# A change to a kernel

A Trainium2 kernel in raw Bass. Each change is traced through the code before it is run; then its result is given, and at the end why.

## The inputs

From the reference program:

~~~python
D_MODEL = 1024
BATCH = 1
SEQ = 512
DEPTH = 1
HEAD_DIM = 64
A_HEADS = 8
A_KV_HEADS = 2
A_WINDOW = 128
B_HEADS = 8
B_KV_GROUPS = 2
CMP_BLOCK = 32
CMP_STRIDE = 16
CMP_HIDDEN = 256
SLC_BLOCK = 64
SLC_TOPK = 16
NSA_WINDOW = 512
NUM_BUCKETS = 32
MAX_DISTANCE = 128
D_FF = 2816
CONV_WIDTH = 3
Q_BLOCK = 128
EPS = 1e-6
NEG = -1e30
BIG = 1e30
A_Q_DIM = A_HEADS * HEAD_DIM
A_KV_DIM = A_KV_HEADS * HEAD_DIM
B_Q_DIM = B_HEADS * HEAD_DIM
B_KV_DIM = B_KV_GROUPS * HEAD_DIM
B_GATE_DIM = 3 * B_HEADS
IN_SPLITS = (A_Q_DIM, A_KV_DIM, A_KV_DIM, B_Q_DIM, B_KV_DIM, B_KV_DIM, B_KV_DIM, B_KV_DIM, B_KV_DIM, B_KV_DIM, B_GATE_DIM, D_MODEL, D_MODEL)
IN_DIM = sum(IN_SPLITS)
IN_OFFSETS = tuple(int(o) for o in np.cumsum(IN_SPLITS)[:-1])
MEM_TOKENS = 256
ROPE_THETA = 10000.0
RMS_EPS = 1e-6
NEG_INF = -1e30
MLA_HEADS = 8
Q_LORA = 256
KV_LORA = 128
MLA_NOPE = 64
MLA_ROPE = 32
MLA_QK = MLA_NOPE + MLA_ROPE
MLA_V = 64
MLA_W = MLA_HEADS * MLA_V
DIFF_HEADS = 4
DIFF_D = 32
def setup_inputs(seed=0):
    out = dict(first_inputs(seed))
    for name, value in second_inputs(seed + 1).items():
        if name != "x":
            out[name + "_2"] = value
    return out
def setup_inputs(seed=0):
    import zlib
    import numpy as np
    out = dict(_drawn_inputs(seed))
    spreads = {}
    factors = {'norm_mix': 8.0,
     'attn_sinks': 8.0,
     'cmp_pos_k': 8.0,
     'norm_ffn': 3.42,
     'conv_b': 6.588,
     'norm_g_2': 8.0,
     'mla_q_norm_g_2': 8.0,
     'mla_kv_norm_g_2': 8.0,
     'mla_qn_g_2': 8.0,
     'mla_kn_g_2': 8.0,
     'diff_qn_g_2': 8.0,
     'diff_kn_g_2': 8.0,
     'diff_lambda_2': 3.683,
     'diff_subln_g_2': 8.0,
     'mem_norm_g_2': 8.0,
     'mem_qn_g_2': 8.0,
     'mem_kn_g_2': 8.0}
    for name, (base, spread) in spreads.items():
        noise = np.random.default_rng([zlib.crc32(name.encode()), seed]).standard_normal(out[name].shape)
        drawn = base * np.exp(spread * noise) if base else spread * noise
        out[name] = __import__('jax').numpy.asarray(drawn.astype(out[name].dtype))
    for name, factor in factors.items():
        out[name] = (out[name] * factor).astype(out[name].dtype)
    return out
~~~

## The kernel

This version passes the check below. Parts that the changes do not touch are left out, as marked.

~~~python
import math
import numpy as np
import concourse.bass as bass
from concourse import mybir
F = mybir.dt.float32
R = mybir.dt.float32r
I32 = mybir.dt.int32
ALU = mybir.AluOpType
ACT = mybir.ActivationFunctionType
AX = mybir.AxisListType
P = 128
SEQ = 512
NT = SEQ // P
# ... lines 14 to 23 left out
EPS = 1e-6
# ... lines 25 to 29 left out
def fills(i):
    return FILL.get(i, []) + TAIL.get(i, [])
# ... lines 32 to 53 left out
for _n, _c in [("g_mix", 8), ("g_ffn", 8), ("g_final", 8), ("g_2", 8), ("g_mem", 8), ("g_q2", 2),
               ("g_kv2", 1), ("subln", 1), ("pos_k", 32), ("pos_v", 32), ("qn_t", 1), ("kn_t", 1), ("conv", 4 * 2 * NF)]:
# ... lines 56 to 65 left out
class Chain:
    def __init__(self, eng, sem):
        self.eng, self.sem, self.n = eng, sem, 0
    def link(self, ins):
        self.n += 1
        ins.then_inc(self.sem, 1)
        self.eng.wait_ge(self.sem, self.n)
def build(nc, t, out):
    from contextlib import ExitStack
    ctx = ExitStack()
    with ctx:
        def sb(name, shape, dt=F):
            return ctx.enter_context(nc.sbuf_tensor(name, shape, dt))
        def sem(name):
            return ctx.enter_context(nc.semaphore(name))
# ... lines 81 to 89 left out
        PB = sb("PB", [P, 7 * SEQ])
        TRI = sb("TRI", [P, SEQ])
        IDN = sb("IDN", [P, P])
        ONE = sb("ONE", [P, P])
        BONE = sb("BONE", [P, P])
# ... lines 95 to 102 left out
        SS = sb("SS", [P, 64])
# ... lines 104 to 107 left out
        PS = ctx.enter_context(nc.psum_tensor("PS", [P, 8, SEQ], F))
# ... lines 109 to 117 left out
        YT, YSQ = PB[:, 5 * SEQ:6 * SEQ], PB[:, 6 * SEQ:7 * SEQ]
        W2 = YT.rearrange("p (w h n) -> p w h n", w=2, h=2)
# ... lines 120 to 129 left out
        def col(name, j=0):
            return CL[:, COL[name] + j:COL[name] + j + 1]
        def row(name, n):
            return RW[:, ROW[name]:ROW[name] + n]
        ld_x = [sem(f"ld_x{j}") for j in range(4)]
        ld_cols, ld_small, ld_mem, ld_bias = sem("ld_cols"), sem("ld_small"), sem("ld_mem"), [sem("ld_bias0"), sem("ld_bias1")]
        ld_oh, ld_tbl, ld_cmp, st_rows, ld_w2 = sem("ld_oh"), sem("ld_tbl"), sem("ld_cmp"), sem("st_rows"), sem("ld_w2")
        raw_loaded = [sem("raw_loaded0"), sem("raw_loaded1")]
        split_hi, split_lo, unit_used = sem("split_hi"), sem("split_lo"), sem("unit_used")
        consts, dve_step, act_step = sem("consts"), sem("dve_step"), sem("act_step")
        n_sq, n_acc, n_tot, n_rin, n_rstd, n_hi, n_lo, scaled = [sem("norm_" + s) for s in
            ("sq", "acc", "tot", "rin", "rstd", "hi", "lo", "scaled")]
        SCALED = dict(proj=0, merge=11, ffn=19, z=19 + 2 * NF)
        ga_done, ga_sig, ua_half, ua_done, ld_xr = [sem(s) for s in ("ga_done", "ga_sig", "ua_half", "ua_done", "ld_xr")]
        spread, mem_sq = sem("spread"), sem("mem_sq")
        mem_hi, mem_lo = sem("mem_hi"), sem("mem_lo")
        mla_sq = sem("mla_sq")
        oh_mm, oh_ev, tbl_ready = sem("oh_mm"), sem("oh_ev"), sem("tbl_ready")
        ang_ready = sem("ang_ready")
        sin_ready = sem("sin_ready")
        proj_hi, proj_out = sem("proj_hi"), sem("proj_out")
        wide = sem("wide")
        late_hi, late_lo = sem("late_hi"), sem("late_lo")
        v_hi, v_lo = sem("v_hi"), sem("v_lo")
        cb_built, cb_hi, cb_lo = sem("cb_built"), sem("cb_hi"), sem("cb_lo")
        gelu_done, gelu_t, gelu_copied, cmp_mm, cmp_hi, cmp_lo = [sem(s) for s in
            ("gelu_done", "gelu_t", "gelu_copied", "cmp_mm", "cmp_hi", "cmp_lo")]
        merge_act, merge_dve = sem("merge_act"), sem("merge_dve")
        x1_done, x2_done = sem("x1_done"), sem("x2_done")
        ffn_act, ffn_dve = sem("ffn_act"), sem("ffn_dve")
        h_tok, h_sq, h_v, h_rin, h_rs, h_nrm, h_tr, h_hi, h_lo = [sem("head_" + s) for s in
            ("tok", "sq", "v", "rin", "rs", "nrm", "tr", "hi", "lo")]
        z_done, lam_sum, lam_exp, vm_hi, vm_lo = [sem(s) for s in ("z_done", "lam_sum", "lam_exp", "vm_hi", "vm_lo")]
        y_out, stored = sem("y_out"), sem("stored")
        diag = sem("diag")
# ... lines 165 to 172 stand in the diff
        WITH_CMP = dict(spans=CAUSAL["spans"] + [(0, 32)] * 4,
                        place=CAUSAL["place"] + [(2, 256 + 32 * q_) for q_ in range(4)], groups=[[1, 4, 5, 6, 7], [0, 2], [3]])
        WINDOW = dict(spans=[(0, 128), (0, 256), (128, 256), (256, 256)],
                      place=[(0, 0), (0, 128), (1, 0), (1, 256)], groups=[[0, 1], [2, 3]])
        MEMORY = dict(spans=[(0, 256)] * 4, place=[(0, 0), (0, 256), (1, 0), (1, 256)], groups=[[0, 1], [2, 3]])
        V_AT = 11
        PT_AB = (14, 18)
        KC = 0
        K_AT = {8: (8, 23), 9: (9, 8), 10: (10, 23)}
        LATE_K = 6
        def key_raw(tile):
            return FX[64 * (tile - 9):64 * (tile - 9) + 64, 5, :]
        CB = (18, 14)
        def turned_slot(name, m):
            if name != "ab":
                return GROUP[name][1][m["n"] % 2]
            return PT_AB[m["i"] % 2] if m["i"] else 18
# ... lines 190 to 198 left out
        for y, (blk, r, g) in enumerate(heads):
            rows = slice(g * DH, g * DH + DH)
            base = dict(qs=part(g, 4 * blk + r), y=y, rows=rows, ytile=4 * blk + r, bank=6 + y % 2, bias=y, h=4 * g + r, scale=DH ** -0.5)
            if blk == 0:
                ab.append(dict(base, kind="bias", ks=[part(w, K_AT[8][g]) for w in (0, 1)], v=[vtok(w, 0) for w in (0, 1)],
                               nkb=4, kb=window_kb, b0=[128, 0, 0, 0], sink=True, first=True, last=True, **WINDOW))
            else:
                for b, tile in ((1, 9), (2, 10)):
                    ab.append(dict(base, kind="bias", ks=[part(w, K_AT[tile][g]) for w in (0, 1)],
                                   v=[vtok(w, b) for w in (0, 1)], nkb=4, kb=causal_kb,
                                   b0=[384 - 128 * q_ for q_ in range(4)], gate=12 * g + 3 * r + b,
                                   first=b == 1, last=b == 2, **(WITH_CMP if b == 1 else CAUSAL)))
# ... lines 211 to 213 left out
        dm = []
        for h in range(4):
            for m in range(2):
# ... lines 217 to 219 left out
                dm.append(dict(kind="bias", h=h, q=[part(w, DQ + h // 2)[rows] for w in (0, 1)],
# ... lines 221 to 224 left out
                               bank=6 + h % 2, first=m == 1, last=m == 1, mode=("hold", "sub")[m], diff=True, **CAUSAL))
        for h in range(4):
# ... lines 227 to 229 left out
            dm.append(dict(kind="bias", b0=[0, 0, 0, 0], h=h, q=[part(w, MQ + h // 2)[rows] for w in (0, 1)],
# ... lines 231 to 233 left out
                           ytile=Y_DM + 2 + h // 2, ztile=6 + h // 2, bank=6 + h % 2, first=True, last=True, **MEMORY))
        dm = [m for n, h in DM_ORDER for m in (dm[2 * h:2 * h + 2] if n == "diff" else dm[8 + h:9 + h])]
        for n, m in enumerate([m for m in dm if m["last"]]):
            m["y"], m["bank"] = n, 6 + n % 2
        mla = []
        for h in range(NH):
            lv = [cat(w, LV, 4).rearrange("p (t n) -> p t n", t=NT) for w in (0, 1)]
            mla.append(dict(kind="bias", q=[part(w, LQ + h)[0:96] for w in (0, 1)],
# ... lines 242 to 245 left out
                            bank=6 + h % 2, first=True, last=True, **CAUSAL))
        for maps in (ab, dm, mla):
            n = ng = nt = 0
            s_bank, t_bank = {}, {}
            for i, m in enumerate(maps):
                m["g0"], m["t0"] = ng, nt
                m["s_free"], m["t_free"] = [], []
                for g, qs in enumerate(m["groups"]):
                    b = m["place"][qs[0]][0]
                    m["s_free"].append(s_bank.get(b))
                    ng += 1
                    s_bank[b] = ("biased", ng)
                    if m.get("mode") != "hold":
                        m["t_free"].append(t_bank.get(b))
                        nt += 1
                        t_bank[b] = nt
                m["g1"], m["t1"] = ng, nt
                m["n0"] = m["t0"] - max(0, i - 8) if maps is ab else m["t0"]
                m["i"], m["prev"] = i, maps[i - 1]
                m["prev2"] = maps[i - 2]["t1"] if i >= 2 else 0
                if m.get("mode") != "hold":
                    n += 1
                m["n"] = n
                if maps is mla or maps is dm and not m.get("diff"):
                    m["yf"] = 1 + len([n for n in maps[:i] if "yf" in n])
                at, m["p"] = 0, []
                for k0, nk in m["spans"]:
                    m["p"].append(at)
                    at += nk
        for m in dm + mla:
            m["pack"] = True
        GROUP = {"ab": (ab, PT_AB), "dm": (dm, PT_DM), "mla": (mla, PT_L)}
        def diff_tile(maps, i):
# ... lines 279 to 285 stand in the diff
            if q >= 4:
                return YT[:, (m["i"] % 2) * P + 32 * (q - 4):(m["i"] % 2) * P + 32 * (q - 3)]
            return prob(m)[:, m["p"][q]:m["p"][q] + m["spans"][q][1]]
        def prob_cmp(m):
            return YT[:, (m["i"] % 2) * P:(m["i"] % 2 + 1) * P]
        def turned_cmp(m):
            return FX[:, 1, (m["i"] % 2) * P:(m["i"] % 2 + 1) * P]
        def v_cmp(q):
            return FX[:, 0, q * P:(q + 1) * P]
        def bias_of(m, q):
            if q >= 4:
                return BCMP[:, m["h"], 56 - 8 * q:88 - 8 * q]
            return bias_row(m)[:, m["b0"][q]:m["b0"][q] + m["spans"][q][1]]
        def bias_row(m):
            if "bias" in m:
                return FX[:, 2 + m["bias"] % 2, :]
            return TRI[:, :]
# ... lines 303 to 308 left out
        HEADS = [
# ... lines 310 to 313 left out
            dict(nt=4, n=416, parts=[(0, 1, 256), (256, 1, 128)], rope=None, kr=True,
                 turn=[(0, 128), (128, 128), (256, 128)], tiles=[*CQ, CKV], rt=R_TWO,
                 gain=[col("g_q2", 0), col("g_q2", 1), col("g_kv2", 0)]),
# ... lines 317 to 363 left out
        def gain_at(name, i, s):
            return col(name, 2 * i + s) if isinstance(i, int) else CL[:, bass.ds(2 * i + (s + COL[name]), 1)]
# ... lines 366 to 370 left out
        def _(sp):
# ... lines 372 to 378 left out
            for c in range(2, UNIT["wout"] + 1):
# ... lines 380 to 384 left out
                elif c < UNIT["ua"]:
                    kind, n = GC[c - UNIT["gc"]]
                    src = w[17 + n] if kind == "cmp" else w[25 + 3 * n]
                elif c < UNIT["merge"]:
                    n = 27 + 6 * (c - UNIT["ua"])
                    dst, src = halves, w[n:n + 4:3, :, 0:512].rearrange("u p c -> p u c")
                elif c < UNIT["wout"]:
# ... lines 392 to 404 left out
            for c in range(UNIT["tok2"] // 2 * 2, NU):
# ... lines 406 to 409 left out
                elif UNIT["zq"] <= c < UNIT["wout2"]:
# ... lines 411 to 415 left out
        def _(pool):
            pool.memset(IDN[:, :], 0.0)
            pool.memset(TRI[:, :], 0.0)
            pool.memset(BONE[:, :], 0.0)
            pool.memset(ONE[:, :], 1.0).then_inc(consts, 1)
            pool.wait_ge(consts, 1)
            pool.affine_select(out=IDN[:, :], in_=IDN[:, :], compare_op=ALU.not_equal, fill=1.0, base=0,
# ... lines 423 to 426 left out
            pool.memset(BONE[0:64, 0:64], 1.0).then_inc(consts, 1)
            pool.wait_ge(consts, 3)
            pool.memset(BONE[64:128, 64:128], 1.0).then_inc(consts, 1)
# ... lines 430 to 436 left out
        def _(act):
# ... lines 438 to 447 left out
            def norm_tile(k, i, s, done=None):
# ... lines 449 to 452 left out
                if done is not None:
# ... lines 454 to 458 left out
            def norm_root(n, *bufs):
                act.wait_ge(n_rin, n)
                for b in bufs:
                    ins = act.activation(b, b, ACT.Sqrt)
# ... lines 463 to 468 left out
            for kt in range(KT):
                if kt % 2 == 0:
                    act.wait_ge(ld_x[kt // 2], 16)
                act.activation(HHI[:, kt, :], X[:, kt, :], ACT.Copy, scale=col("g_mix", kt)).then_inc(n_hi, 1)
# ... lines 473 to 537 left out
            ins.then_inc(v_hi, 1)
            blocks_high(1)
            def gate_a(n):
                act.wait_ge(ga_done, n + 1)
                act.activation(X[:, n, :], X[:, n, :], ACT.Tanh, scale=0.5).then_inc(ga_sig, 1)
            u = UNIT["gc"]
            for c in range(len(AHEAD)):
                stream(u + c + 2)
                if c == 0:
                    act.wait_ge(spread, 16 * 11)
                    bias_load(0)
                    bias_load(1)
                for h in (2 * c, 2 * c + 1):
                    act.dma_start(BCMP[:, h, :], bias_c[h]).then_inc(ld_cmp, 16)
            def attention(name):
                maps, pts = GROUP[name]
                A = ATT[name]
# ... lines 555 to 562 stand in the diff
                            act.wait_ge(A["pv"], m["n"] - 2)
                        if name == "ab" and i - 1 == 0:
                            used(gc_unit("cmp", 3))
                        if name == "ab" and i - 1 == 1:
                            act.wait_ge(A["pv"], 1)
                        if name == "ab" and i - 1 == 2:
                            used(gc_unit("cmp", 7))
                        pt = turned_slot(name, m)
                        for g, qs in enumerate(m["groups"]):
                            act.wait_ge(A["turned"], m["t0"] + g + 1)
                            for q in [q for q in qs if q <= 4]:
                                for to, src in turned_aps(m, pt, q, 0):
                                    ins = act.activation(to, src, ACT.Copy)
                            ins.then_inc(A["p_hi"], 1)
                    if name == "ab" and i == LAST_CMP + 2:
                        act.wait_ge(gelu_t, 1)
                        act.activation(FX[:, 7, :], PS[:, 2, :], ACT.Copy).then_inc(gelu_copied, 1)
# ... lines 580 to 592 left out
                    if i + 1 < len(maps):
# ... lines 594 to 601 left out
                        if m.get("sink"):
# ... lines 603 to 605 left out
                        if "bias" in m and m["last"] and m["bias"] + 1 < 16 and m["bias"] >= 1:
# ... lines 607 to 618 left out
                    if name == "ab" and UA_FILL.get(i - 1, 0) % 2:
# ... lines 620 to 622 left out
                    if tile is not None:
                        act.wait_ge(dm_y, tile + 1)
                        act.activation(hi(Y_DM + tile), YT, ACT.Copy).then_inc(dm_hi, 1)
                    if 0 <= i - 2 < len(maps) and maps[i - 2]["last"]:
# ... lines 627 to 629 left out
                        if name == "ab":
                            act.activation(yt[rows, :], PS[rows, m["bank"], :], ACT.Copy).then_inc(A["y_hi"], 1)
                        elif m.get("diff"):
                            if m["h"] == 2:
                                act.wait_ge(dm_lo, 1)
                            act.activation(YT[rows, :], PS[rows, m["bank"], :], ACT.Copy).then_inc(A["y_hi"], 1)
                            if m["h"] % 2:
                                act.wait_ge(A["y_hi"], m["y"] + 1)
                                act.activation(YSQ, YT, ACT.Square).then_inc(dm_sq, 1)
                        else:
                            act.wait_ge(A["y_f"], m["yf"])
                            act.activation(yt[rows, :], PS[rows, m["bank"], :], ACT.Copy).then_inc(A["y_hi"], 1)
# ... lines 642 to 658 left out
            def memory_high():
                used(UNIT["down"] + 21)
                for kt in range(KT):
                    act.activation(mem_part[0][:, kt, :], memx[:, 256 * kt:256 * kt + 256], ACT.Copy,
                                   scale=col("g_mem", kt)).then_inc(mem_hi, 1)
# ... lines 664 to 722 left out
            def head_root(k):
                act.wait_ge(h_rin, k + 1)
                n = 64 if k < 4 else 16
                act.activation(SS[:, 0:n], SS[:, 0:n], ACT.Sqrt).then_inc(h_rs, 1)
            def head_hi(k):
                h = HEADS[k]
                act.wait_ge(h_tr, k + 1)
                for j, tile in enumerate(h["tiles"]):
                    w = h["turn"][0][1]
                    if h.get("memk"):
                        ins = act.activation(hi(tile), PS[:, 4, :], ACT.Copy, scale=h["gain"][j])
                    elif "gain" in h:
# ... lines 735 to 739 left out
            def mla_squares(k):
# ... lines 741 to 744 left out
                for tk in range(NT):
                    if kpart:
                        act.activation(MLA_SQ[:, tk, :, 64:96], KR[:, tk, None, :].broadcast_to([P, 4, 32]), ACT.Square)
# ... lines 748 to 808 left out
            act.wait_ge(k_mm, 1)
# ... lines 810 to 812 left out
            act.wait_ge(k_mm, 2)
# ... lines 814 to 824 left out
            attention("dm")
# ... lines 826 to 840 left out
        def _(dve):
            chain = Chain(dve, dve_step)
            link = chain.link
            def norm_tile(k, i, s):
# ... lines 845 to 848 left out
                for m in range(per):
# ... lines 850 to 853 left out
                    dve.tensor_tensor(ACC[m], ACC[m], SQ[n % 2], ALU.add).then_inc(n_acc, 1)
            def mean_inverse(dst, src):
                link(dve.tensor_scalar(dst, src, 1.0 / D, EPS, ALU.mult, ALU.add))
                return dve.reciprocal(dst, dst)
            def scale(bank):
                dve.tensor_tensor(PS[:, bank, :], PS[:, bank, :], RSTD, ALU.mult).then_inc(scaled, 1)
# ... lines 860 to 868 left out
            for kt in range(KT):
                dve.wait_ge(n_hi, kt + 1)
                dve.scalar_tensor_tensor(out=HLO[:, kt, :], in0=X[:, kt, :], scalar=col("g_mix", kt),
                                         in1=HHI[:, kt, :].bitcast(F), op0=ALU.mult, op1=ALU.subtract).then_inc(n_lo, 1)
            weight_low(1)
            for kt in range(KT):
# ... lines 875 to 877 left out
                dve.tensor_tensor(ACC[0], ACC[0], SQ[kt % 2], ALU.add).then_inc(n_acc, 1)
# ... lines 879 to 911 left out
            def blocks(w):
                for g in range(2):
                    rows = slice(64 * g, 64 * g + 64)
                    for par in range(2):
# ... lines 916 to 918 left out
                        ins = dve.tensor_tensor(cb[64 * par:64 * par + 64, :, g, 0:N_CMP], src,
                                                pos[:, :, None].broadcast_to([64, 16, N_CMP]), ALU.add)
# ... lines 921 to 942 left out
            def biased(A, m):
                pr = prob(m)
                if m["i"] and m["prev"].get("mode") == "sub":
# ... lines 946 to 948 left out
                if m.get("cmp") is not None and m["bias"] == 8:
# ... lines 950 to 953 left out
                for g, qs in enumerate(m["groups"]):
                    dve.wait_ge(A["scores"], m["g0"] + g + 1)
                    for q in qs:
                        (b, o), (_, nk) = m["place"][q], m["spans"][q]
                        init = NSINK[:, m["h"]:m["h"] + 1] if m.get("sink") else 3e38
                        ins = dve.tensor_tensor_reduce(prob_of(m, q), PS[:, b, o:o + nk], bias_of(m, q), -m["scale"], init,
                                                       ALU.add, ALU.min, stat(m, NMAX)[:, q:q + 1])
                    ins.then_inc(A["biased"], 1)
            def normed(A, m):
                pr = prob(m)
                dve.wait_ge(A["exped"], m["i"] + 1)
                if m.get("sink"):
                    link(dve.tensor_tensor(stat(m, SUM), stat(m, SUM), stat(m, SINK), ALU.add))
                link(dve.reciprocal(stat(m, WT), stat(m, SUM)))
# ... lines 968 to 976 left out
                if m.get("mode") == "sub":
                    link(dve.tensor_tensor(stat(m, WT), stat(m, WT), LAM[:, 0:1].broadcast_to([P, NT]), ALU.mult))
                for qs in m["groups"][:2] if "ks" in m else m["groups"]:
                    for q in qs:
                        if q >= 4:
                            if q == 4:
                                p4 = prob_cmp(m).rearrange("p (q c) -> p q c", q=NT)
                                ins = dve.tensor_tensor(p4, p4, c4[:, :, None].broadcast_to([P, NT, 32]), ALU.mult)
# ... lines 985 to 987 left out
                        if m.get("mode") == "sub":
                            o = PB[:, (1 - m["i"] % 2) * 1280:(2 - m["i"] % 2) * 1280][:, m["p"][q]:m["p"][q] + m["spans"][q][1]]
                            ins = dve.scalar_tensor_tensor(out=ap, in0=ap, scalar=w, in1=o, op0=ALU.mult, op1=ALU.add)
                        else:
                            ins = dve.tensor_scalar(ap, ap, w, None, ALU.mult)
                    if m.get("mode") != "hold":
                        ins.then_inc(A["normed"], 1)
                if m.get("mode") == "hold":
                    link(ins)
            def attention(name):
                maps, pts = GROUP[name]
                A = ATT[name]
                for i in range(-1, len(maps) + (2 if name == "ab" else 3)):
                    steps = [(biased, i + 1), (normed, i)]
                    for f, j in (steps[::-1] if name == "dm" else steps):
                        if 0 <= j < len(maps):
                            f(A, maps[j])
                    if name == "ab" and i == LAST_CMP + 3:
                        dve.wait_ge(cmp_hi, 1)
                        for g in range(2):
                            rows, kc = slice(64 * g, 64 * g + 64), slice(KC + 32 * g, KC + 32 * g + 32)
                            for half in (slice(0, 64), slice(64, 128)):
                                low_from_psum(lo(22)[half, kc], hi(22)[rows, kc], PS[rows, 2, 64 * g:64 * g + 32])
                        for q in range(NT):
                            ins = dve.tensor_copy(v_cmp(q)[32 * q:32 * q + 32, :], PS[0:32, 2, P:2 * P])
# ... lines 1013 to 1020 stand in the diff
                    if 0 <= i - 3 < len(maps) and "yf" in maps[i - 3]:
                        m = maps[i - 3]
                        rows = m["rows"]
                        dve.wait_ge(A["y_hi"], m["y"] + 1)
                        low_from_psum(lo(m["ytile"])[rows, :], hi(m["ytile"])[rows, :], PS[rows, m["bank"], :]).then_inc(A["y_lo"], 1)
                    if 0 <= i - 1 < len(maps) and maps[i - 1].get("mode") != "hold":
                        m = maps[i - 1]
                        pt = turned_slot(name, m)
                        for g, qs in enumerate(m["groups"]):
                            dve.wait_ge(A["p_hi"], m["t0"] + g + 1)
                            for q in [q for q in qs if q < 4]:
                                for (to_lo, src), (to_hi, _) in zip(turned_aps(m, pt, q, 1), turned_aps(m, pt, q, 0)):
                                    ins = low_from_psum(to_lo, to_hi, src)
                            ins.then_inc(A["p_lo"], 1)
                    if name == "ab":
                        for kind, n in fills(i - 1):
                            if kind == "ga":
# ... lines 1038 to 1047 left out
                    if name == "ab" and i - 1 in UA_FILL:
# ... lines 1049 to 1052 left out
                            dve.wait_ge(ua_half, n // 2 + 1)
                        dve.wait_ge(ga_sig, n + 1)
                        dve.scalar_tensor_tensor(out=X[:, n, :], in0=X[:, n, :], scalar=1.0, in1=PS[:, ua_bank(n), :],
                                                 op0=ALU.add, op1=ALU.mult).then_inc(ua_done, 1)
                    if tile is not None:
                        dve.wait_ge(dm_hi, tile + 1)
                        low_from_psum(lo(Y_DM + tile), hi(Y_DM + tile), YT).then_inc(dm_lo, 1)
                    if 0 <= i - 2 < len(maps) and maps[i - 2]["last"]:
                        m = maps[i - 2]
                        rows, yh, yl = m["rows"], hi(m["ytile"]), lo(m["ytile"])
                        ps = PS[rows, m["bank"], :]
                        if name == "ab":
                            dve.wait_ge(A["y_hi"], m["y"] + 1)
                            low_from_psum(yl[rows, :], yh[rows, :], ps).then_inc(A["y_lo"], 1)
                        elif not m.get("diff"):
                            dve.wait_ge(A["pv"], m["n"])
                            dve.tensor_tensor(ps, ps, FX[rows, m["ztile"], :], ALU.mult).then_inc(A["y_f"], 1)
# ... lines 1070 to 1078 stand in the diff
                ang = COS[:, :, 0:16]
                link(dve.tensor_tensor(ang, KR[:, :, 0:1].broadcast_to([P, NT, 16]),
                                       row("inv", 16)[:, None, :].broadcast_to([P, NT, 16]), ALU.mult))
                magic = 1.5 * 2.0 ** 23
                c1, c2, c3 = 6.28125, float(np.float32(2 * math.pi - 6.28125)), 0.0
                c3 = 2 * math.pi - c1 - c2
                for n, dst, shift in ((1, COS, 0.25), (2, SIN, 0.0)):
                    turns, r = KR[:, :, 16:32], dst[:, :, 16:32]
                    link(dve.tensor_scalar(turns, ang, 1.0 / (2 * math.pi), shift, ALU.mult, ALU.add))
                    link(dve.tensor_scalar(turns, turns, magic, magic, ALU.add, ALU.subtract))
                    link(dve.scalar_tensor_tensor(out=r, in0=turns, scalar=-c1, in1=ang, op0=ALU.mult, op1=ALU.add))
                    for c in (c2, c3):
                        link(dve.scalar_tensor_tensor(out=r, in0=turns, scalar=-c, in1=r, op0=ALU.mult, op1=ALU.add))
                    link(dve.tensor_scalar(r, r, shift * 2 * math.pi, 3.1415925, ALU.add, ALU.min))
                    link(dve.tensor_scalar(r, r, -3.1415925, None, ALU.max))
                    if n == 2:
                        dve.memset(SS[:, :], 1.0).then_inc(ang_ready, 1)
            for j in range(4):
# ... lines 1097 to 1112 left out
                for e in range(2):
                    dve.wait_ge(merge_dve, 6 * j + 1 + e)
                    dve.scalar_tensor_tensor(out=FX[:, 4 + 2 * e + s, :], in0=X[:, 2 * j + e, :], scalar=0.5,
                                             in1=FX[:, 4 + 2 * e + s, :], op0=ALU.mult, op1=ALU.add).then_inc(merge_dve, 1)
# ... lines 1117 to 1120 left out
            def memory_low():
                for kt in range(KT):
                    dve.wait_ge(mem_hi, kt + 1)
                    dve.scalar_tensor_tensor(out=mem_part[1][:, kt, :], in0=memx[:, 256 * kt:256 * kt + 256],
                                             scalar=col("g_mem", kt), in1=mem_part[0][:, kt, :].bitcast(F),
                                             op0=ALU.mult, op1=ALU.subtract).then_inc(mem_lo, 1)
            def residual(name, per, done, k=None):
                def one(i):
                    for s in range(2):
# ... lines 1130 to 1133 left out
                        dve.tensor_tensor(x, PS[:, s, :], x, ALU.add).then_inc(done, 1)
                        if k is not None:
# ... lines 1136 to 1146 left out
            def ffn(i):
                for s in range(2):
# ... lines 1149 to 1152 left out
                    for tap in (1, 0):
                        for e in range(2):
# ... lines 1155 to 1162 left out
                            dve.scalar_tensor_tensor(out=y, in0=PS[:, 2 * e + s, 0:SEQ - sh], scalar=cv[:, tap:tap + 1],
                                                     in1=y, op0=ALU.mult, op1=ALU.add).then_inc(ffn_dve, 1)
# ... lines 1165 to 1185 left out
            def head_norm(k):
# ... lines 1187 to 1193 left out
                for o, g, w in h["parts"]:
                    ss = SS[:, at:at + nt * g]
# ... lines 1196 to 1201 left out
                    link(dve.tensor_reduce(ss, src, AX.X, ALU.add))
                    flat = SS[:, at:at + nt * g]
                    link(dve.tensor_scalar(flat, flat, 1.0 / w, EPS, ALU.mult, ALU.add))
                    groups.append((at, o, g, w))
                    at += nt * g
                dve.reciprocal(SS[:, 0:at], SS[:, 0:at]).then_inc(h_rin, 1)
# ... lines 1208 to 1210 left out
                for a0, o, g, w in groups:
                    for tk in range(nt):
                        v = tok[:, tk, o:o + g * w].rearrange("p (g w) -> p g w", g=g)
                        r = SS[:, a0 + tk * g:a0 + (tk + 1) * g]
                        ins = dve.tensor_tensor(v, v, r[:, :, None].broadcast_to([P, g, w]), ALU.mult)
                    link(ins)
                if h["rope"] is not None:
                    o, g, w, f = h["rope"]
                    for tk in range(nt):
# ... lines 1220 to 1222 left out
                        for e in range(2):
                            half = slice(8 * e, 8 * e + 8)
                            dve.tensor_tensor(a[:, half], v[:, half], TURN_C[:, e, tk, None, :].broadcast_to([P, 8, 32]), ALU.mult)
                        for e in range(2):
                            half = slice(8 * e, 8 * e + 8)
                            for x, y in ((0, 16), (16, 0)):
                                ins = dve.tensor_tensor(b[:, half, x:x + 16], v[:, half, y:y + 16],
                                                        TURN_S[:, e, tk, None, x:x + 16].broadcast_to([P, 8, 16]), ALU.mult)
                    link(ins)
                    for tk in range(nt):
# ... lines 1233 to 1235 left out
                        ins = dve.tensor_tensor(v, a, b, ALU.add)
# ... lines 1237 to 1242 left out
                link(dve.memset(SS[:, at:at + 1], 1.0) if at < 64 else dve.memset(LAM[:, 3:4], 1.0))
                dve.nop().then_inc(h_nrm, 1)
            def head_lo(k):
                h = HEADS[k]
                dve.wait_ge(h_hi, k + 1)
                for j, tile in enumerate(h["tiles"]):
# ... lines 1249 to 1252 left out
                    elif "gain_t" in h:
# ... lines 1254 to 1259 left out
            def mla_norm(k):
                h = HEADS[k]
                tok = TOK[:, 0:1536].rearrange("p (t h e) -> p t h e", t=NT, h=4)
                r = SS[:, 0:16].rearrange("p (t h) -> p t h", t=NT)
                dve.wait_ge(mla_sq, k - 3)
                link(dve.tensor_reduce(r, MLA_SQ, AX.X, ALU.add))
                link(dve.tensor_scalar(SS[:, 0:16], SS[:, 0:16], 1.0 / 96, EPS, ALU.mult, ALU.add))
                dve.reciprocal(SS[:, 0:16], SS[:, 0:16]).then_inc(h_rin, 1)
# ... lines 1268 to 1271 left out
                for tk in range(NT):
                    rt = r[:, tk, :, None]
                    if h["kpart"]:
                        dve.tensor_tensor(tok[:, tk, :, 64:96], KR[:, tk, None, :].broadcast_to([P, 4, 32]),
                                          rt.broadcast_to([P, 4, 32]), ALU.mult)
                    dve.tensor_tensor(tok[:, tk, :, 0:w], token_psum(h["kpart"], tk).rearrange("p (h e) -> p h e", h=4),
                                      rt.broadcast_to([P, 4, w]), ALU.mult).then_inc(h_tok, 1)
# ... lines 1279 to 1284 left out
                link(dve.tensor_tensor(v, v, g[:, None, None, :].broadcast_to([P, NT, 4, 32]), ALU.mult))
                for half in range(2):
                    two = slice(2 * half, 2 * half + 2)
                    v = tok[:, two, :, 64:96]
                    dve.tensor_tensor(MLA_ROT[:, 0], v, COS[:, two, None, :].broadcast_to([P, 2, 4, 32]), ALU.mult)
                    for x, y in ((0, 16), (16, 0)):
                        ins = dve.tensor_tensor(MLA_ROT[:, 1, :, :, x:x + 16], v[:, :, :, y:y + 16],
                                                SIN[:, two, None, x:x + 16].broadcast_to([P, 2, 4, 16]), ALU.mult)
                    link(ins)
                    ins = dve.tensor_tensor(v, MLA_ROT[:, 0], MLA_ROT[:, 1], ALU.add)
# ... lines 1295 to 1297 left out
            def x_final():
                for c in range(KT):
                    dve.scalar_tensor_tensor(out=X[:, c, :], in0=X[:, c, :], scalar=col("g_final", c), in1=FX[:, 7, :],
                                             op0=ALU.mult, op1=ALU.mult)
            def turn_tables():
                for e, g in enumerate(("dqn", "dkn")):
                    gain = row(g, 32)
                    dve.tensor_tensor(TURN_C[:, e], COS[:, :, :], gain[:, None, :].broadcast_to([P, NT, 32]), ALU.mult)
                    for x, y in ((0, 16), (16, 0)):
                        ins = dve.tensor_tensor(TURN_S[:, e, :, x:x + 16], SIN[:, :, x:x + 16],
                                                gain[:, None, y:y + 16].broadcast_to([P, NT, 16]), ALU.mult)
                link(ins)
            def z_scale(z, bank):
                dve.wait_ge(unit_used, UNIT["zq"] + ZQ.index(f"z{z}") + 1)
                dve.tensor_tensor(FX[:, z, :], PS[:, bank, :], RSTD, ALU.mult).then_inc(scaled, 1)
            for n, name in enumerate(("mkn", "mqn")):
                for half in range(2):
                    dve.tensor_copy(YT[:, P * n + 64 * half:P * n + 64 * half + 64], row(name, 64))
            dve.wait_ge(n_rstd, 3)
            for a, o in ((ACC[0], 0), (ACC[1], R_TWO)):
                ins = dve.tensor_tensor(a.rearrange("p (t c) -> p t c", t=NT), IDN[:, None, :].broadcast_to([P, NT, P]),
                                        RT[:, o:o + NT, None].broadcast_to([P, NT, P]), ALU.mult)
# ... lines 1320 to 1339 left out
            dve.tensor_reduce(LAM[:, 0:2], prod, AX.X, ALU.add).then_inc(lam_sum, 1)
# ... lines 1341 to 1351 left out
            link(dve.tensor_scalar(LAM[:, 0:1], LAM[:, 0:1], -LAM_INIT, None, ALU.add))
            dve.wait_ge(h_tr, 8)
            attention("dm")
# ... lines 1355 to 1361 left out
        def _(pe):
            def three(dst, a, b, first, last, **kw):
                pe.matmul(dst, a[0], b[0], start=first, stop=False, **kw)
                pe.matmul(dst, a[0], b[1], start=False, stop=False, **kw)
                return pe.matmul(dst, a[1], b[0], start=False, stop=last, **kw)
# ... lines 1367 to 1371 left out
            def unit_T(c, bank, acts, n=0, i=0, subs=range(8), first=True, last=True, norm=None, tile_ready={}):
                arrive(c, n, i)
                subs = list(subs)
                for j in subs:
                    if j in tile_ready:
                        pe.wait_ge(*tile_ready[j])
                    if norm is not None:
                        pe.wait_ge(n_lo, 8 * norm + j + 1)
                    ins = three(PS[:, bank, :], weight(c, j), acts(j), first and j == subs[0], last and j == subs[-1])
# ... lines 1381 to 1407 left out
            def unit_tok(c, n, toks, acts, banks, first, last, kts=2, pitch=None, inc=True, free=None):
                arrive(c)
                for tk in toks:
                    if free is not None:
                        pe.wait_ge(h_tok, min(free + tk + 1, free + HEADS[HEAD_AT[free]]["nt"]))
                    for j in range(kts):
                        a = acts(c, j)
                        a = (a[0][:, tk * P:(tk + 1) * P], a[1][:, tk * P:(tk + 1) * P])
                        ins = three(PS[:, banks + tk, 0:n], a, weight(c, j, n, pitch or n), first and j == 0, last and j == kts - 1)
# ... lines 1417 to 1447 left out
            def compressed(step):
                if step == LAST_CMP + 1:
                    pe.wait_ge(gelu_done, 1)
                    for j in range(4):
                        ins = pe.transpose(PS[:, 2, j * P:(j + 1) * P], FX[:, 6, j * P:(j + 1) * P], IDN[:, :])
# ... lines 1453 to 1464 left out
            def scores(A, m):
                if "qs" in m and m["i"] in (10, 11):
                    pe.wait_ge(late_lo, m["i"] - 9)
                for g, qs in enumerate(m["groups"]):
# ... lines 1469 to 1471 left out
                    elif m.get("sink"):
# ... lines 1473 to 1485 left out
            def turn(A, m):
                pr = prob(m)
                for g, qs in enumerate(m["groups"]):
# ... lines 1489 to 1494 left out
                    elif "bias" in m:
                        pe.wait_ge(ga_done, 1 if m.get("sink") else 8)
                    for q in qs:
                        if q >= 4:
                            if q == 4:
                                ins = pe.transpose(PS[:, 5, 256:384], prob_cmp(m), IDN[:, :])
                            continue
                        (b, o), (k0, nk) = m["place"][q], m["spans"][q]
                        for j in range(nk // P):
                            p0 = m["p"][q] + j * P
                            ins = pe.transpose(PS[:, 3 + b, o + j * P:o + (j + 1) * P], pr[:, p0:p0 + P], IDN[:, :])
                    ins.then_inc(A["turned"], 1)
            def values(name, A, m, pts):
                pe.wait_ge(A["p_lo"], m["t1"])
                y = m["y"]
                if m["first"] and y >= 2:
                    if name != "dm":
                        pe.wait_ge(A["y_lo"], y - 1)
                    else:
# ... lines 1514 to 1521 stand in the diff
                    pe.wait_ge(ua_done, y - 8)
                pt = turned_slot(name, m)
                for kb in range(m["nkb"]):
                    q0, q1 = m["kb"](kb)
                    ins = three(PS[:, m["bank"], q0:q1], [m["v"][w](kb) for w in (0, 1)],
                                [turned_block(m, pt, kb, w) for w in (0, 1)],
                                m["first"] and kb == 0, m["last"] and kb == m["nkb"] - 1, skip_group_check=True)
                for q in range(NT if "cmp" in m else 0):
                    ins = pe.matmul(PS[:, m["bank"], q * P:(q + 1) * P], v_cmp(q), turned_cmp(m),
                                    start=False, stop=False, skip_group_check=True)
                ins.then_inc(A["pv"], 1)
            def attention(name):
                maps, pts = GROUP[name]
                A = ATT[name]
                for i in range(-2, len(maps) + 2):
                    if name == "dm" and i == 0:
                        pe.wait_ge(h_lo, 8)
                    if name == "dm" and i == 1:
                        pe.wait_ge(z_done, 8)
                    if name == "mla" and i == 0:
                        pe.wait_ge(ATT["dm"]["y_lo"], 4)
                        pe.wait_ge(dm_lo, 2)
                    if name == "ab" and i + 2 == 8:
                        pe.wait_ge(cmp_lo, 1)
                    if 0 <= i + 2 < len(maps):
                        scores(A, maps[i + 2])
                    if name == "ab":
                        filler(A, i)
                    if 0 <= i < len(maps) and maps[i].get("mode") != "hold":
                        turn(A, maps[i])
                    if name == "ab":
                        up_a(A, i)
                    if name == "ab":
                        for u in FILL.get(i, []):
                            gc(*u)
                    if name == "ab" and i in (LAST_CMP + 1, LAST_CMP + 2):
                        compressed(i)
# ... lines 1559 to 1566 stand in the diff
                        for u in TAIL.get(i, []):
                            gc(*u)
                    if name == "ab" and i == len(maps):
                        gate_b(0, 1)
            def gate_b(j, e):
                unit_T(UNIT["merge"] + 3 * j + e, 4 * (j % 2) + e, H).then_inc(unit_used, 1)
            def up_a(A, i):
                if i in UA_FILL:
                    n = UA_FILL[i]
                    c = UNIT["ua"] + n // 2
                    if n == 7:
                        pe.wait_ge(A["biased"], ab[-1]["g1"])
                    else:
                        pe.wait_ge(A["y_lo"], 8 + n)
                    half = 4 * (n % 2)
                    unit_T(c, ua_bank(n), lambda j: (hi(j - half), lo(j - half)),
# ... lines 1583 to 1643 left out
            def head_turn(k):
# ... lines 1645 to 1648 left out
                for tk in range(h["nt"]):
                    for j, (o, w) in enumerate(h["turn"]):
                        dst = PS[0:w, 4, (2 * j + tk) * P:(2 * j + tk + 1) * P] if h.get("memk") \
                            else PS[0:w, 4 + j, tk * P:(tk + 1) * P]
                        ins = pe.transpose(dst, TOK[:, tk * h["n"] + o:tk * h["n"] + o + w], IDN[:, :])
# ... lines 1654 to 1667 left out
            for n in range(2):
                ins = pe.matmul(PS[:, 5, 10 + n:11 + n], YT[:, P * n:P * n + P], IDN[:, 0:1], start=True, stop=True)
            ins.then_inc(n_tot, 1)
            cq = lambda c_, j: (hi(CQ[j]), lo(CQ[j]))
            def key_part(k, banks):
# ... lines 1673 to 1678 left out
                ins.then_inc(k_mm, 1)
# ... lines 1680 to 1715 left out
            unit_T(UNIT["zq"] + 8, 2, H).then_inc(unit_used, 1)
            arrive(UNIT["zq"] + 10)
            pe.wait_ge(h_tok, tiles_before(5) + 2)
            key_part(6, 2)
            pe.wait_ge(h_tok, tiles_before(5) + 4)
            unit_T(UNIT["zq"] + 9, 3, H).then_inc(unit_used, 1)
            head_turn(5)
            pe.wait_ge(h_tok, tiles_before(6) + 4)
            key_part(7, 2)
            head_turn(6)
            head_turn(7)
            pe.wait_ge(h_tok, tiles_before(7) + 4)
            pe.wait_ge(scaled, SCALED["z"] + 8)
            pe.wait_ge(h_lo, 4)
            attention("dm")
            def value_part():
# ... lines 1732 to 1737 stand in the diff
                    ins = three(PS[:, (3, 4, 5, 2)[tk], :], a, (WHI[:, c % 2, 512:1024], WLO[:, c % 2, 512:1024]), True, True)
                ins.then_inc(unit_used, 1)
            value_part()
            pe.wait_ge(vm_lo, 4)
            attention("mla")
            yo = lambda j: (hi(LQ + j), lo(LQ + j)) if j < 4 else (hi(Y_DM + j - 4), lo(Y_DM + j - 4))
            dense("wout2", yo, y_out, [4, 5, 6, 7, 0, 1, 2, 3],
                  {4: (ATT["mla"]["biased"], mla[-1]["g1"]), 0: (ATT["mla"]["y_lo"], 4), 2: (ATT["mla"]["y_lo"], 6),
                   3: (ATT["mla"]["y_lo"], 8)})
    return nc
def _t5_bucket(dist):
    dist = np.maximum(dist, 0)
    d = np.maximum(dist, 1).astype(np.float32)
    large = 16 + (np.log(d / np.float32(16)) / np.float32(math.log(8.0)) * np.float32(16)).astype(np.int32)
    return np.where(dist < 16, dist, np.minimum(large, NBUCKET - 1))
def _onehot():
# ... lines 1754 to 1832 left out
~~~

## The check

Each version is built for the chip and then run in the instruction-level simulator with its race detector on. The run must end, and the outputs must be finite and agree with the reference within bounds. A version can fail by a data race, a semaphore race, a deadlock, NaN or inf, wrong values, a read of memory that it has not written, or a refusal by the build. The simulator fills memory that was never written with NaN and refuses most reads of bytes that still belong to an earlier tile. The race detector takes semaphore waits and drains, with what follows from them, as order. Queue order serves between TensorE's matmuls and transposes, except in the row-tile case below; on another engine it does not order a compute instruction's write after an earlier compute instruction's read, whatever the distance. It also counts as data races, when nothing orders them, two engines on one PSUM bank and 32-partition quadrant, reads included; two matmuls from different row tiles of one tiling mode into one bank and quadrant; and two Pool instructions in which different Q7 cores both read or both write the same 16 partitions, the cores being counted from each operand's start partition. A wait on an engine's compute instruction covers its earlier compute instructions. Most reads of SBUF or PSUM bytes last written under another tensor's name are refused, padding included.

## Change 1, to the kernel above

~~~diff
--- before.py
+++ after.py
@@ -165,8 +165,8 @@
         ATT = {g: {s: sem(f"{g}_{s}") for s in
                    ("scores", "biased", "exped", "normed", "turned", "p_hi", "p_lo", "pv", "y_f", "y_hi", "y_lo")}
                for g in ("ab", "dm", "mla")}
-        dm_sq, dm_tot, dm_rin, dm_rstd, dm_y, dm_hi, dm_lo, k_mm = [sem(s) for s in
-            ("dm_sq", "dm_tot", "dm_rin", "dm_rstd", "dm_y", "dm_hi", "dm_lo", "k_mm")]
+        dm_sq, dm_tot, dm_rin, dm_rstd, dm_spread, dm_y, dm_hi, dm_lo, k_mm = [sem(s) for s in
+            ("dm_sq", "dm_tot", "dm_rin", "dm_rstd", "dm_spread", "dm_y", "dm_hi", "dm_lo", "k_mm")]
         DM_ORDER = [("mem", 0), ("diff", 0), ("diff", 1), ("mem", 1), ("diff", 2), ("diff", 3), ("mem", 2), ("mem", 3)]
         CAUSAL = dict(spans=[(0, 128), (0, 256), (0, 384), (0, 512)], place=[(0, 0), (2, 0), (0, 128), (1, 0)],
                       groups=[[1], [0, 2], [3]])
@@ -279,7 +279,8 @@
             if 0 <= i < len(maps) and maps[i].get("diff") and maps[i]["last"] and maps[i]["h"] % 2:
                 return maps[i]["h"] // 2
             return None
-        DIFF_BANK = [m["bank"] for m in dm if m.get("diff") and m["last"] and m["h"] % 2]
+        DIFF_SUMS = PS[:, 5, 256:264]
+        DIFF_RSTD = PS[:, 2:6:3, 256:512]
         def prob(m):
             return PB[:, (m["i"] % 2) * 1280:(m["i"] % 2 + 1) * 1280]
         def prob_of(m, q):
@@ -555,8 +556,9 @@
                 for i in range(-1, len(maps) + (3 if name == "dm" else 2)):
                     tile = diff_tile(maps, i - 4)
                     if tile is not None:
-                        act.wait_ge(dm_rin, 2 * tile + 2)
-                        act.activation(YSQ, YSQ, ACT.Sqrt).then_inc(dm_rstd, 1)
+                        act.wait_ge(dm_rin, tile + 1)
+                        act.activation(YSQ.rearrange("p (g e) -> p g e", g=8), SS[:, 0:8, None].broadcast_to([P, 8, 64]),
+                                       ACT.Sqrt).then_inc(dm_rstd, 1)
                     if 0 <= i - 1 < len(maps) and maps[i - 1].get("mode") != "hold":
                         m = maps[i - 1]
                         if m["n"] > 2:
@@ -1013,8 +1015,9 @@
                         ins.then_inc(cmp_lo, 1)
                     tile = diff_tile(maps, i - 4)
                     if tile is not None:
-                        dve.wait_ge(dm_rstd, tile + 1)
-                        link(dve.scalar_tensor_tensor(out=YT, in0=YT, scalar=col("subln"), in1=YSQ,
+                        dve.wait_ge(dm_spread, tile + 1)
+                        two = YT.rearrange("p (s c) -> p s c", s=2)
+                        link(dve.scalar_tensor_tensor(out=two, in0=two, scalar=col("subln"), in1=DIFF_RSTD,
                                                       op0=ALU.mult, op1=ALU.mult))
                         dve.scalar_tensor_tensor(out=YT, in0=YT, scalar=1.0 - LAM_INIT, in1=FX[:, 4 + tile, :],
                                                  op0=ALU.mult, op1=ALU.mult).then_inc(dm_y, 1)
@@ -1070,9 +1073,8 @@
                     if diff_tile(maps, i - 3) is not None:
                         tile = diff_tile(maps, i - 3)
                         dve.wait_ge(dm_tot, tile + 1)
-                        dve.tensor_scalar(YSQ, PS[:, DIFF_BANK[tile], :], 1.0 / 64, EPS, ALU.mult, ALU.add).then_inc(dm_rin, 1)
-                        dve.wait_ge(dm_rin, 2 * tile + 1)
-                        dve.reciprocal(YSQ, YSQ).then_inc(dm_rin, 1)
+                        link(dve.tensor_scalar(SS[:, 0:8], DIFF_SUMS, 1.0 / 64, EPS, ALU.mult, ALU.add))
+                        dve.reciprocal(SS[:, 0:8], SS[:, 0:8]).then_inc(dm_rin, 1)
             attention("ab")
             def rope_angles():
                 link(dve.tensor_copy(KR[:, :, 0], POS[:, :]))
@@ -1514,8 +1516,6 @@
                         before = [n for n in dm if n["last"]][y - 2]
                         if not before.get("diff"):
                             pe.wait_ge(A["y_lo"], before["yf"])
-                        elif before["h"] % 2:
-                            pe.wait_ge(dm_rin, 2 * (before["h"] // 2) + 1)
                         else:
                             pe.wait_ge(A["y_hi"], y - 1)
                 if m["first"] and name == "ab" and y > 8:
@@ -1559,8 +1559,17 @@
                     if diff_tile(maps, i - 3) is not None:
                         tile = diff_tile(maps, i - 3)
                         pe.wait_ge(dm_sq, tile + 1)
-                        pe.matmul(PS[:, DIFF_BANK[tile], :], BONE[:, :], YSQ, start=True, stop=True,
-                                  skip_group_check=True).then_inc(dm_tot, 1)
+                        for tk in range(NT):
+                            ins = pe.matmul(DIFF_SUMS[:, 2 * tk:2 * tk + 2], YSQ[:, tk * P:(tk + 1) * P], BONE[:, 0:P:64],
+                                            start=True, stop=True, skip_group_check=True)
+                        ins.then_inc(dm_tot, 1)
+                    if diff_tile(maps, i - 4) is not None:
+                        tile = diff_tile(maps, i - 4)
+                        pe.wait_ge(dm_rstd, tile + 1)
+                        for tk in range(NT):
+                            ins = pe.matmul(DIFF_RSTD[:, tk // 2, tk % 2 * P:(tk % 2 + 1) * P], YSQ[:, tk * P:(tk + 1) * P],
+                                            IDN[:, :], start=True, stop=True, skip_group_check=True)
+                        ins.then_inc(dm_spread, 1)
                     if 0 <= i - 1 < len(maps) and maps[i - 1].get("mode") != "hold":
                         values(name, A, maps[i - 1], pts)
                     if name == "ab":
@@ -1732,6 +1741,8 @@
                 c = UNIT["zq"] + 10
                 pe.wait_ge(ATT["dm"]["p_lo"], dm[-1]["t1"])
                 for tk in range(NT):
+                    if tk == 2:
+                        pe.wait_ge(dm_y, 2)
                     if tk == 3:
                         pe.wait_ge(ATT["dm"]["biased"], dm[-1]["g1"])
                     a = (hi(CKV)[:, tk * P:(tk + 1) * P], lo(CKV)[:, tk * P:(tk + 1) * P])
~~~

### Trace

1. Hunks in order.
 - A semaphore `dm_spread` is added.
 - `DIFF_BANK` gives way to `DIFF_SUMS` (bank 5, columns 256:264) and `DIFF_RSTD` (banks 2 and 5, columns 256:512).
 - ACT waits `dm_rin` at `tile + 1` and writes `YSQ` as the root of `SS[:, 0:8]`, broadcast.
 - DVE waits `dm_spread` and multiplies `YT` by `DIFF_RSTD`.
 - DVE forms the mean and reciprocal in `SS[:, 0:8]`, with one `dm_rin` increment per tile.
 - PE `values` drops one `dm_rin` wait.
 - PE makes four N=2 matmuls into `DIFF_SUMS`, then four identity matmuls into `DIFF_RSTD`.
 - `value_part` waits `dm_y` at 2 before tk 2.

2. Map numbering. `DM_ORDER` gives mem0 = 0, diff0 = 1,2, diff1 = 3,4, mem1 = 5, diff2 = 6,7, diff3 = 8,9, mem2 = 10, mem3 = 11. The odd-h last diff maps are 4 and 9. So `diff_tile(maps, i - 3)` fires at i = 7 and 12, and `diff_tile(maps, i - 4)` at i = 8 and 13. PE runs `range(-2, 14)`, so it reaches 13, and ACT and DVE reach 14. No trip is lost.

3. Are the numbers right? Sums: `YSQ[:, tk*P:(tk+1)*P]` is stationary with channels as K and tokens as M. `BONE[:, 0:P:64]` picks columns 0 and 64, which are the two halves' indicators. Output [128, 2] lands at column 2·tk+s. ACT spreads SS column g = 2·tk+s over 64 columns, so `YSQ` column tk·128+s·64+e holds the rstd of that token and channel. The identity matmul turns this to [channel, token]. tk 0,1 go to bank 2 and tk 2,3 to bank 5, matching `"p (s c) -> p s c"` with s=2, c=256. The values agree.

4. Operand rules. The multiply has one PSUM tensor (`DIFF_RSTD`), `YT` in SBUF and a scalar in SBUF; the PSUM page allows one PSUM tensor input. Its later dim steps three banks inside the partition, which is legal for a read. Each matmul output stays in one bank. Legal.

5. Does the dropped wait in `values` leave bank 6 or 7 open? The old sums lived there and no longer do. For y=4, before is diff1 (y=2), and the remaining `pe.wait_ge(A["y_hi"], y - 1)` asks for 3, the count after ACT's copy of y=2 into `YT`. That line closes it.

6. `YSQ` and `SS` reuse. ACT overwrites `YSQ` after `dm_rin`, which follows DVE's `dm_tot` wait, hence PE's read. The next Square, at i=11, comes after ACT's `dm_y` wait at i=8, hence after `dm_spread` and the second PE read. `SS` is rewritten at i=12, after DVE waited `dm_spread` 1, which follows `dm_rstd` 1. Both hold. `link` orders the DVE pair on `SS`.

7. Can it hang around i=7 and 8? PE i=7 does scores(9), turn(7), sums. DVE i=7 does normed(7), biased(8), then waits `dm_tot`. ACT i=8 waits `dm_rin` 1. PE i=8 does scores(10), then waits `dm_rstd`, which ACT posts at the head of i=8. DVE i=8 does normed(8), biased(9), then waits `dm_spread`, before its `p_lo` work, and PE's values(7) comes after the spread. No cycle shows in the printed lines. Lines 1469–1494, which hold PE's bank-free waits, are left out.

8. Bank 5 at the sums. PE turn(7) writes `PS[:, 3 + b, ...]`; map 7 is CAUSAL, whose first group [1] has place (2, 0), so bank 5 columns 0:256. The sums follow on PE at i=7. ACT's next bank 5 read is the `p_hi` copy of map 7 at i=8, and that sits behind `act.wait_ge(dm_rin, tile + 1)`, so the sums and the DVE read of `DIFF_SUMS` are already over. Map 6 is hold, so ACT copies no turned block at i=7. That access is ordered.

9. Bank 2 at the spread. DVE biased(9) reads bank 2 columns 0:256 as its first group. Before the spread, PE issues scores(10), MEMORY, in banks 0 and 1. Map 10's `s_free` entries name the `biased` counts of map 9's later groups, which cover group 0 too, DVE completing in order. The wait itself is in a left-out line, but the bookkeeping points that way. ACT does not read bank 2 there.

10. Bank 5 at the spread. Who else uses it at i=8? ACT order at i=8 is printed whole: the wait on `dm_rin`, then `act.activation(YSQ..., ACT.Sqrt).then_inc(dm_rstd, 1)`, then immediately the block for `maps[7]`, which is mode sub. n of map 7 is 5 (1 for mem0, 2 diff0, 3 diff1, 4 mem1, 5 diff2), so its wait is `pv` at 3, long met. It then waits `turned` at t0+1, posted by PE at i=7 before the sums, so also met. It copies the turned blocks of q=1, which turn(7) put in bank 5, to SBUF.

11. PE at i=8 waits only `pe.wait_ge(dm_rstd, tile + 1)` and writes tk 0,1 in bank 2, then tk 2,3 in bank 5 columns 256:512, all 128 partitions. `dm_rstd` is posted by the Sqrt, before the copies. Does PE wait on `p_hi` of map 7 first? Only values(7) waits on `p_lo`, and it is issued after the spread; scores(10) waits on `biased`; turn(8) is skipped as hold. Does ACT wait on `dm_spread`? No, only DVE does. Nothing orders ACT's read of bank 5 with PE's write of bank 5.

12. The columns are disjoint (0:256 against 256:512), but the PSUM page states that two engines on one bank and quadrant collide whichever columns they touch. Both streams start from the same Sqrt completion, so overlap is likely too. `turned_aps` is left out, yet its source must be where `turn` wrote.

13. Remaining places. DVE's `p_lo` read of bank 5 at i=8 comes after its `dm_spread` wait. At i=13 no map 12 exists, and maps 10 and 11 use banks 3 and 4, so tile 1 has no such copy. In `value_part`, `dm_y` 2 covers banks 5 (tk 2) and 2 (tk 3). Those hold.

14. Weighing: arithmetic, counts and the other handoffs traced stand. The fault found is PE's spread into bank 5 against ACT's copy of map 7's first group at i=8, unordered on every schedule. The forecast is a data race by PSUM bank conflict.

Verdict before the run: it fails with a data race (chance of passing: 7 in 100).

### Result

The version failed with a data race.

~~~text
PsumBankConflict: PSUM bank conflict (core 0): PE WRITE(PS) and the earlier Activation READ(PS) both use PSUM bank 5, partitions 0-31, and nothing orders them: the earlier instruction is Activation instruction #861 and engine PE is only synchronized with Activation instructions through #860.
Prior Instruction I-1866 : ACT Activation wait:S[dm_turned]>=11 out=[dt.float32r@HHI_set+1408:[[4096, 128], [384, 2], [1, 128]]] in=[dt.float32@PS_set+2560:[[4096, 128], [1, 256]], 0, 1, 0] func=ActivationFunctionType.Copy  update:S[dm_p_hi]++1
Current Instruction I-8537 :  PE Matmult out=[dt.float32@PS_set+2816:[[4096, 128], [1, 128]]] in=[dt.float32@IDN_set:[[128, 128], [1, 128]], dt.float32@PB_set+3328:[[3584, 128], [1, 128]]] start_tensor_calc=True stop_tensor_calc=True tile_size=(128, 128) tile_position=(0, 0) 
~~~

## Trying a fix

Step 11 found this fault. ACT #861 is map 7's first-group copy (`dm_turned` 11 = t0 10 + 1) from bank 5; PE's write is the spread's tk 2 at 2816. The repair makes PE wait for `p_hi` at that group's count.

~~~diff
--- before.py
+++ after.py
@@ -1567,4 +1567,6 @@
                         tile = diff_tile(maps, i - 4)
                         pe.wait_ge(dm_rstd, tile + 1)
+                        if i - 1 < len(maps):
+                            pe.wait_ge(A["p_hi"], maps[i - 1]["t0"] + 1)
                         for tk in range(NT):
                             ins = pe.matmul(DIFF_RSTD[:, tk // 2, tk % 2 * P:(tk % 2 + 1) * P], YSQ[:, tk * P:(tk + 1) * P],
~~~

At i=8 PE waits `p_hi` 11, so ACT's bank 5 read ends before the spread, and through `dm_spread` before DVE's read too. The wait cannot close a cycle: turn(7) was issued at i=7, and ACT copies right after its Sqrt, before waiting on `dm_y`. At i=13 there is no map 12, so no wait. The remaining risk is a second conflict in left-out lines, chiefly the bank-free waits in `scores` and `turn`. Chance of passing: 87 in 100.

The patched version passed the check.

The pass confirms that the added wait suffices in the simulator, and that no second conflict or deadlock is left; the patched version was not run on a chip. It cures the fault: PE waits only for the copy that shares bank 5, and at i=13 for none. It gives up the overlap of that copy with the spread, both its bank 2 half and its bank 5 half, and keeps all of the change.

## Why change 1 failed

The deciding rule is the check's: two engines on one PSUM bank and 32-partition quadrant need an order, whatever the columns. The PSUM page states the same for the chip, so an unordered run there risks status 1004 and wrong data (not run). Before the change there was no spread, since DVE multiplied by `YSQ` in SBUF; the sums went to bank 6 or 7, which `turn` never writes, and `pe.wait_ge(dm_sq, tile + 1)` put them after ACT's copies out of that bank.

The trace in hindsight. Steps 10 to 12 decided it: ACT's copy directly after the Sqrt, PE's spread behind `dm_rstd` alone, and one bank despite disjoint columns. Step 10's "printed whole" holds only up to the copy of map 7, since later lines of ACT's trip are left out; the fault does not rest on them. Step 9 rested on a left-out line for the `s_free` waits, and the pass of the patched version supports its reading. Step 12 took the copy's source from `turn`, as `turned_aps` is left out; the printed input at PS+2560 settles that. Step 13's reading of tile 1 also agrees with the pass: the patched version adds no wait at i=13 and still writes bank 5 there.

To carry over. When a change puts a PSUM result into spare columns of a bank, list every other engine's access to that bank in the quadrants written, in the same loop trip and in any trip that may overlap it. Check that a wait, direct or through other waits, orders each one before or after the write; a semaphore posted just before an access does not cover that access.
